# Keeping the last Strassen operand of the FFN output product in SBUF, and a longer wait inside the gated norm of the SSD branch

A Trainium2 kernel in Tile, reviewed for correctness before it was run.

## The reference

~~~python
import math
import jax, jax.numpy as jnp
from jax import lax
import numpy as np
D_MODEL = 1024
BATCH = 1
SEQ = 1024
DEPTH = 1
DEC_BATCH = 8
DEC_SEQ = 8
PAST_LEN = 8192
PAGE_SIZE = 128
D_FF = 2816
POOL_WINDOWS = (2, 4, 8, 16)
N_POOL_GROUPS = 4
POOL_WIDTH = D_MODEL
POOL_GROUP = POOL_WIDTH // N_POOL_GROUPS
POOL_HIST = 16 - 1
SSD_EXPAND = 2
D_INNER = SSD_EXPAND * D_MODEL
SSD_HEAD_DIM = 64
N_SSD_HEADS = D_INNER // SSD_HEAD_DIM
N_SSD_GROUPS = 4
HEADS_PER_GROUP = N_SSD_HEADS // N_SSD_GROUPS
D_STATE = 128
CONV_WIDTH = 4
BC_DIM = N_SSD_GROUPS * D_STATE
CONV_DIM = D_INNER + 2 * BC_DIM
CHUNK = 128
N_BRANCHES = 2
IN_PROJ_DIM = POOL_WIDTH + D_INNER + CONV_DIM + N_SSD_HEADS + N_BRANCHES * D_MODEL
EPS = 1e-6
kernel_name = 'hybrid_pool_ssd_macaron_step'
def rmsnorm(x, g):
    xf = x.astype(jnp.float32)
    y = xf * lax.rsqrt(jnp.mean(xf * xf, axis=-1, keepdims=True) + EPS)
    return (y * g.astype(jnp.float32)).astype(x.dtype)
def swiglu(x, w_in, w_out):
    gu = x @ w_in
    g, u = gu[..., :D_FF], gu[..., D_FF:]
    return (jax.nn.silu(g) * u) @ w_out
def pool_mix(u_ext, T, out_pos0, w_group, scale):
    Bsz = u_ext.shape[0]
    f32 = jnp.float32
    uf = u_ext.astype(f32)
    cs = jnp.concatenate([jnp.zeros((Bsz, 1, POOL_WIDTH), f32), jnp.cumsum(uf, axis=1)], axis=1)
    pos = out_pos0 + jnp.arange(T)
    means = []
    for gi, w in enumerate(POOL_WINDOWS):
        c0, c1 = gi * POOL_GROUP, (gi + 1) * POOL_GROUP
        s = cs[:, POOL_HIST + 1:, c0:c1] - cs[:, POOL_HIST + 1 - w:POOL_HIST + 1 - w + T, c0:c1]
        cnt = jnp.minimum(pos + 1, w).astype(f32)
        means.append(s / cnt[None, :, None])
    d = jnp.concatenate(means, axis=-1) - uf[:, POOL_HIST:]
    d = d.astype(u_ext.dtype).reshape(Bsz, T, N_POOL_GROUPS, POOL_GROUP)
    y = jnp.einsum('btgc,gcd->btgd', d, w_group).reshape(Bsz, T, POOL_WIDTH)
    return y * scale
def causal_conv(xbc, hist, w, b):
    T = xbc.shape[1]
    xp = jnp.concatenate([hist, xbc], axis=1)
    y = b + xp[:, 0:T] * w[0]
    for k in range(1, CONV_WIDTH):
        y = y + xp[:, k:k + T] * w[k]
    return jax.nn.silu(y), xp[:, -(CONV_WIDTH - 1):]
def ssd_scan(x, dt, A, bm, cm, h0):
    f32 = jnp.float32
    Bsz, T = x.shape[0], x.shape[1]
    L = min(CHUNK, T)
    pad = (-T) % L
    if pad:
        padf = lambda a: jnp.pad(a, [(0, 0), (0, pad)] + [(0, 0)] * (a.ndim - 2))
        x, dt, bm, cm = padf(x), padf(dt), padf(bm), padf(cm)
    Tp = T + pad
    nc = Tp // L
    G, R, P, N = N_SSD_GROUPS, HEADS_PER_GROUP, SSD_HEAD_DIM, D_STATE
    xr = x.astype(f32).reshape(Bsz, nc, L, G, R, P)
    dtr = dt.astype(f32).reshape(Bsz, nc, L, G, R)
    br = bm.astype(f32).reshape(Bsz, nc, L, G, N)
    cr = cm.astype(f32).reshape(Bsz, nc, L, G, N)
    a_cs = jnp.cumsum(dtr * A.reshape(G, R), axis=2)
    xdt = xr * dtr[..., None]
    acs_t = jnp.moveaxis(a_cs, 2, -1)
    causal = jnp.tril(jnp.ones((L, L), dtype=bool))
    seg = jnp.where(causal, acs_t[..., :, None] - acs_t[..., None, :], -jnp.inf)
    decay = jnp.exp(seg)
    cb = jnp.einsum('bclgn,bcsgn->bcgls', cr, br)
    y_diag = jnp.einsum('bcgrls,bcsgrp->bclgrp', cb[:, :, :, None] * decay, xdt)
    decay_end = jnp.exp(a_cs[:, :, -1:] - a_cs)
    st = jnp.einsum('bclgn,bclgr,bclgrp->bcgrpn', br, decay_end, xdt)
    chunk_decay = jnp.exp(a_cs[:, :, -1])
    def step(h, inp):
        s_c, d_c = inp
        return h * d_c[..., None, None] + s_c, h
    h_last, h_prev = lax.scan(step, h0.astype(f32).reshape(Bsz, G, R, P, N),
                              (jnp.moveaxis(st, 1, 0), jnp.moveaxis(chunk_decay, 1, 0)))
    h_prev = jnp.moveaxis(h_prev, 0, 1)
    y_off = jnp.einsum('bclgn,bcgrpn,bclgr->bclgrp', cr, h_prev, jnp.exp(a_cs))
    y = (y_diag + y_off).reshape(Bsz, Tp, N_SSD_HEADS, P)[:, :T]
    return y, h_last.reshape(Bsz, N_SSD_HEADS, P, N)
def token_mixing(hn, pool_hist, out_pos0, conv_hist, ssm_h0, w_in, pool_w_group, pool_scale,
                 pool_w_out, conv_w, conv_b, dt_bias, a_log, d_skip, ssd_norm, ssd_w_out, w_o):
    f32 = jnp.float32
    Bsz, T, _ = hn.shape
    proj = hn @ w_in
    s1 = POOL_WIDTH
    s2 = s1 + D_INNER
    s3 = s2 + CONV_DIM
    s4 = s3 + N_SSD_HEADS
    u, z, xbc, dt_raw, gate_logits = (proj[..., :s1], proj[..., s1:s2], proj[..., s2:s3],
                                      proj[..., s3:s4], proj[..., s4:])
    u_ext = jnp.concatenate([pool_hist.astype(u.dtype), u], axis=1)
    branch_pool = pool_mix(u_ext, T, out_pos0, pool_w_group, pool_scale) @ pool_w_out
    new_pool = u_ext[:, -POOL_HIST:]
    xbc_c, new_conv = causal_conv(xbc, conv_hist.astype(xbc.dtype), conv_w, conv_b)
    xs = xbc_c[..., :D_INNER].reshape(Bsz, T, N_SSD_HEADS, SSD_HEAD_DIM)
    bm = xbc_c[..., D_INNER:D_INNER + BC_DIM].reshape(Bsz, T, N_SSD_GROUPS, D_STATE)
    cm = xbc_c[..., D_INNER + BC_DIM:].reshape(Bsz, T, N_SSD_GROUPS, D_STATE)
    dt = jax.nn.softplus(dt_raw.astype(f32) + dt_bias.astype(f32))
    A = -jnp.exp(a_log.astype(f32))
    y, new_ssm = ssd_scan(xs, dt, A, bm, cm, ssm_h0)
    y = y + d_skip.astype(f32)[:, None] * xs.astype(f32)
    yg = (y.reshape(Bsz, T, D_INNER) * jax.nn.silu(z.astype(f32)))
    yg = yg.reshape(Bsz, T, N_SSD_GROUPS, D_INNER // N_SSD_GROUPS)
    yg = yg * lax.rsqrt(jnp.mean(yg * yg, axis=-1, keepdims=True) + EPS)
    y = (yg.reshape(Bsz, T, D_INNER) * ssd_norm.astype(f32)).astype(hn.dtype)
    branch_ssd = y @ ssd_w_out
    gates = jax.nn.sigmoid(gate_logits.astype(f32)).reshape(Bsz, T, N_BRANCHES, D_MODEL)
    merged = (gates[:, :, 0] * branch_pool.astype(f32) + gates[:, :, 1] * branch_ssd.astype(f32)).astype(hn.dtype)
    return merged @ w_o, new_pool, new_conv, new_ssm
def setup_inputs(seed: int = 0) -> dict:
    key = jax.random.key(seed)
    ks = iter(jax.random.split(key, 32))
    nrm = lambda shape, scale: scale * jax.random.normal(next(ks), shape, jnp.float32)
    gain = lambda shape: 1.0 + nrm(shape, 0.05)
    Lr = DEPTH
    x_prompt = nrm((BATCH, SEQ, D_MODEL), 1.0)
    x_sample = nrm((DEC_BATCH, DEC_SEQ, D_MODEL), 1.0)
    state_pool = nrm((Lr, DEC_BATCH, POOL_HIST, POOL_WIDTH), 1.0)
    state_conv = nrm((Lr, DEC_BATCH, CONV_WIDTH - 1, CONV_DIM), 1.0)
    state_ssm = nrm((Lr, DEC_BATCH, N_SSD_HEADS, SSD_HEAD_DIM, D_STATE), 0.5)
    norm_ffn1 = gain((Lr, D_MODEL))
    ffn1_w_in = nrm((Lr, D_MODEL, 2 * D_FF), D_MODEL ** -0.5)
    ffn1_w_out = nrm((Lr, D_FF, D_MODEL), D_FF ** -0.5)
    norm_mix = gain((Lr, D_MODEL))
    w_in = nrm((Lr, D_MODEL, IN_PROJ_DIM), D_MODEL ** -0.5)
    pool_w_group = nrm((Lr, N_POOL_GROUPS, POOL_GROUP, POOL_GROUP), POOL_GROUP ** -0.5)
    pool_scale = gain((Lr, POOL_WIDTH))
    pool_w_out = nrm((Lr, POOL_WIDTH, D_MODEL), POOL_WIDTH ** -0.5)
    conv_w = nrm((Lr, CONV_WIDTH, CONV_DIM), CONV_WIDTH ** -0.5)
    conv_b = nrm((Lr, CONV_DIM), 0.02)
    dt0 = jnp.exp(jax.random.uniform(next(ks), (Lr, N_SSD_HEADS), jnp.float32,
                                     minval=math.log(1e-3), maxval=math.log(1e-1)))
    dt_bias = dt0 + jnp.log(-jnp.expm1(-dt0))
    a_log = jnp.log(jax.random.uniform(next(ks), (Lr, N_SSD_HEADS), jnp.float32, minval=1.0, maxval=16.0))
    d_skip = gain((Lr, N_SSD_HEADS))
    ssd_norm = gain((Lr, D_INNER))
    ssd_w_out = nrm((Lr, D_INNER, D_MODEL), D_INNER ** -0.5)
    w_o = nrm((Lr, D_MODEL, D_MODEL), D_MODEL ** -0.5)
    norm_ffn2 = gain((Lr, D_MODEL))
    ffn2_w_in = nrm((Lr, D_MODEL, 2 * D_FF), D_MODEL ** -0.5)
    ffn2_w_out = nrm((Lr, D_FF, D_MODEL), D_FF ** -0.5)
    norm_final = gain((D_MODEL,))
    return {'x_prompt': x_prompt, 'x_sample': x_sample, 'state_pool': state_pool,
            'state_conv': state_conv, 'state_ssm': state_ssm, 'norm_ffn1': norm_ffn1,
            'ffn1_w_in': ffn1_w_in, 'ffn1_w_out': ffn1_w_out, 'norm_mix': norm_mix, 'w_in': w_in,
            'pool_w_group': pool_w_group, 'pool_scale': pool_scale, 'pool_w_out': pool_w_out,
            'conv_w': conv_w, 'conv_b': conv_b, 'dt_bias': dt_bias, 'a_log': a_log,
            'd_skip': d_skip, 'ssd_norm': ssd_norm, 'ssd_w_out': ssd_w_out, 'w_o': w_o,
            'norm_ffn2': norm_ffn2, 'ffn2_w_in': ffn2_w_in, 'ffn2_w_out': ffn2_w_out,
            'norm_final': norm_final}
def reference(x_prompt, x_sample, state_pool, state_conv, state_ssm, norm_ffn1, ffn1_w_in,
              ffn1_w_out, norm_mix, w_in, pool_w_group, pool_scale, pool_w_out, conv_w, conv_b,
              dt_bias, a_log, d_skip, ssd_norm, ssd_w_out, w_o, norm_ffn2, ffn2_w_in,
              ffn2_w_out, norm_final):
    def layer(x, pool_hist, out_pos0, conv_hist, h0, l):
        x = x + 0.5 * swiglu(rmsnorm(x, norm_ffn1[l]), ffn1_w_in[l], ffn1_w_out[l])
        mix, new_pool, new_conv, new_ssm = token_mixing(
            rmsnorm(x, norm_mix[l]), pool_hist, out_pos0, conv_hist, h0, w_in[l], pool_w_group[l],
            pool_scale[l], pool_w_out[l], conv_w[l], conv_b[l], dt_bias[l], a_log[l], d_skip[l],
            ssd_norm[l], ssd_w_out[l], w_o[l])
        x = x + mix
        x = x + 0.5 * swiglu(rmsnorm(x, norm_ffn2[l]), ffn2_w_in[l], ffn2_w_out[l])
        return x, new_pool, new_conv, new_ssm
    xp, xs = x_prompt, x_sample
    pp, cp, sp, ps, cs, ss = [], [], [], [], [], []
    for l in range(DEPTH):
        xp, a, b, c = layer(xp, jnp.zeros((BATCH, POOL_HIST, POOL_WIDTH), xp.dtype), 0,
                            jnp.zeros((BATCH, CONV_WIDTH - 1, CONV_DIM), xp.dtype),
                            jnp.zeros((BATCH, N_SSD_HEADS, SSD_HEAD_DIM, D_STATE), jnp.float32), l)
        pp.append(a); cp.append(b); sp.append(c)
        xs, d, e, f = layer(xs, state_pool[l], PAST_LEN, state_conv[l], state_ssm[l], l)
        ps.append(d); cs.append(e); ss.append(f)
    y_prompt = rmsnorm(xp, norm_final)
    y_sample = rmsnorm(xs, norm_final)
    return (y_prompt, y_sample, jnp.stack(pp), jnp.stack(cp), jnp.stack(sp),
            jnp.stack(ps), jnp.stack(cs), jnp.stack(ss))
_drawn_inputs = setup_inputs
def setup_inputs(seed=0):
    import zlib
    import numpy as np
    out = dict(_drawn_inputs(seed))
    spreads = {}
    factors = {'pool_scale': 2.941, 'd_skip': 22.967, 'norm_ffn2': 3.301, 'ssd_norm': 2.734}
    for name, (base, spread) in spreads.items():
        noise = np.random.default_rng([zlib.crc32(name.encode()), seed]).standard_normal(out[name].shape)
        drawn = base * np.exp(spread * noise) if base else spread * noise
        out[name] = __import__('jax').numpy.asarray(drawn.astype(out[name].dtype))
    for name, factor in factors.items():
        out[name] = (out[name] * factor).astype(out[name].dtype)
    return out
~~~

## The kernel before

This version passed the check below.

Parts that the change does not touch are left out, as marked.

~~~python
from contextlib import ExitStack
import concourse.bass as bass
import concourse.tile as tile
from concourse import mybir
from concourse.masks import make_identity
from concourse._compat import with_exitstack
F32 = mybir.dt.float32
F32R = mybir.dt.float32r
I32 = mybir.dt.int32
AF = mybir.ActivationFunctionType
ALU = mybir.AluOpType
P = 128
D = 1024
KD = D // P
FF = 2816
NFF = FF // P
SEQ = 1024
NB, NT = 8, 8
NS = NB * NT
EPS = 1e-6
HIST = 15
CH = 128
NH, NG, HPG, HD, DS = 32, 4, 8, 64, 128
CONVD = 3072
OFF_U, OFF_Z, OFF_X, OFF_B, OFF_C = 0, 1024, 3072, 5120, 5632
OFF_DT, OFF_G0, OFF_G1 = 6144, 6176, 7200
HALVES = (0, 1)
NTOK = (512, 576)
PIECES = (((0, 512),), ((0, 288), (288, 576)), ((0, 256),), ((256, 576),))
HALF_OF = (0, 1, 1, 1)
NPAIR = (256, 288)
N_ACT, N_PAIR, N_BIG, N_PD = 42, 8, 3, 4
N_RAW, N_W = 6, 3
N_FX, N_S, N_PDF = 17, 4, 6
N_PLAIN, N_APART = (3, 2), 1
N_GATE = (6, 4)
PRODUCTS = (("1", 0), ("2", 1), ("6", 0), ("5", 2), ("7", 0), ("3", 2), ("4", 0))
N_FP = 4
STEP = (5.0, 3.8)
STEP_S = 1.0
POST, RIPE = 1.0, 3.0
GP = (1.5, 1.2)
HN_AT, HN_PACE, HN_R = 3.0, 3.0, 2.0
MP = 2.0
R_WAIT0 = 3.5
R_WAIT = 0.5
F_Y = 0.5
X1_AT = 4.0
T_AT, T_PACE = 2.0, 1.5
TURN_AT, CONST_AT = 60.0, 40.0
HP, HP_ST, HP_EV, HP_SC = 40, 0, 60, 80
SETS = (((0,), (1, 2), (3,)), ((0, 1), (2,), (3,)))
N_LEAD = (3, 1)
PART_AT, PART_W, PART_PACE = 20.0, 6.0, 3.0
NKK, NQ, NA = NFF // 2, 272, 32
# ... lines 56 to 61 left out
IN_PAIRS = "457"
RES2 = {2: (0, (4, 5, 6, 7)), 3: (0, (0, 1, 2, 3)), 4: (1, (0, 1, 2, 3)), 5: (1, (4, 5, 6, 7))}
X_AT, X_PACE, X_LAG, X_LAG_END = 2.0, 1.6, 6, 4
RES_PACE = 3.0
SUM_PACE = 1.5
# ... lines 67 to 76 left out
):
    nc = tc.nc
    V, S, T, G = nc.vector, nc.scalar, nc.tensor, nc.gpsimd
    dma = nc.sync.dma_start
    cp = ctx.enter_context(tc.tile_pool(name="const", bufs=1))
    sp = ctx.enter_context(tc.tile_pool(name="work", bufs=2))
    dp = ctx.enter_context(tc.tile_pool(name="dram", bufs=1, space=bass.MemoryType.DRAM))
# ... lines 84 to 87 left out
    def act(shape=(P, 576), dt=F32, name="a"):
        return sp.tile(list(shape), dt, tag="act", bufs=N_ACT, name=nm(name))
    def pair(n, name="hl"):
        t = sp.tile([P, 2, 576], F32R, tag="pair", bufs=N_PAIR, name=nm(name))
        return t[:, 0, :n], t[:, 1, :n], t
    stage = {}
    def open_stage(name, npd):
        st = ExitStack()
        stage["p"] = st.enter_context(tc.tile_pool(name=name, bufs=2))
        stage["ps"] = st.enter_context(tc.tile_pool(name=name + "_psum", bufs=8, space=bass.MemoryType.PSUM))
        stage["npd"], stage["name"] = npd, name
        return st
    def big(dt=F32, name="b"):
        return stage["p"].tile([P, 4, 576], dt, tag="big", bufs=N_BIG, name=nm(name))
    def small(shape, name="s", bufs=2, dt=F32, pool=None):
        return (pool or stage["p"]).tile(list(shape), dt, tag=name, bufs=bufs, name=nm(name))
    def fx(dt=F32, name="x"):
        if stage["name"] == "mix":
            return act((P, 576), dt, name)
        return stage["p"].tile([P, 592], dt, tag="fx", bufs=N_FX, name=nm(name))
    def psum(tag="ps", name="ps"):
        npd = stage["npd"]
        return stage["ps"].tile([P, 512], F32, tag=tag, bufs=npd if tag == "pd" else 8 - npd, name=nm(name))
# ... lines 111 to 131 left out
    def hold_back(d):
        for c in chains:
            c.due += d
    def finish(c):
        while not c.done:
            c.step()
# ... lines 138 to 149 left out
    def const(shape, src, name):
        t = cp.tile(list(shape), F32, tag=name, name=name)
        nc.scalar.dma_start(t, src)
        return t
    ident = cp.tile([P, P], F32, tag="ident", name="ident")
    make_identity(nc, ident)
    ones = cp.tile([P, P], F32, tag="ones", name="ones")
    G.memset(ones, 1.0)
    mhalf = cp.tile([P, 8], F32, tag="mhalf", name="mhalf")
# ... lines 159 to 174 left out
    cols = cp.tile([P, nr], F32, tag="cols", name="cols")
# ... lines 176 to 186 left out
    tri = cp.tile([P, P], F32, tag="tri", name="tri")
    strict = cp.tile([P, P], F32, tag="strict", name="strict")
    tri_s = cp.tile([NS, NS], F32, tag="tri_s", name="tri_s")
    strict_s = cp.tile([NS, NS], F32, tag="strict_s", name="strict_s")
    bsel = cp.tile([NS, NB], F32, tag="bsel", name="bsel")
    bsel3 = cp.tile([96, 4], F32, tag="bsel3", name="bsel3")
    invcnt = cp.tile([P, 16], F32, tag="invcnt", name="invcnt")
    dtb = cp.tile([NH, 1], F32, tag="dtb", name="dtb")
    Abc = cp.tile([P, NH], F32, tag="Abc", name="Abc")
    Dcol = cp.tile([P, 16], F32, tag="Dcol", name="Dcol")
    hp = [0]
    late = []
    def load_consts():
        yield from load_cols(nr0, nr1)
        yield from load_cols(nr1, nr)
        for t, src in ((tri, c_tri), (strict, c_strict), (tri_s, c_tri_s), (strict_s, c_strict_s), (bsel, c_bsel),
                       (invcnt, c_invcnt.partition_broadcast(P)), (dtb, dt_bias[0].rearrange("(h o) -> h o", o=1)),
# ... lines 204 to 206 left out
        dsk = d_skip[0].rearrange("(q h) -> h q", h=2)
        for hh in range(2):
            hold(Dcol[hh * HD :], late[1][hh * HD : hh * HD + 1, 0, :1])
            dma(Dcol[hh * HD : (hh + 1) * HD, :], dsk[hh].partition_broadcast(HD))
        for i in range(3):
            hold(bsel3[i * 32 :], late[1][i * 32 : i * 32 + 1, 0, :1])
# ... lines 213 to 216 left out
    xspill = [[dp.tile([P, NTOK[h]], F32, tag=f"xs{h}_{m}", name=f"xspill{h}_{m}") for m in range(KD)] for h in HALVES]
    accd = [[dp.tile([P, NTOK[h]], F32, tag=f"ac{h}_{m}", name=f"accd{h}_{m}") for m in range(KD)] for h in HALVES]
    acs_d = [dp.tile([4, NH, CH], F32, tag=f"acsd{h}", name=f"acsd{h}") for h in HALVES]
    eac_d = [dp.tile([4, NH, CH], F32, tag=f"eacd{h}", name=f"eacd{h}") for h in HALVES]
    acs_sd = dp.tile([NH, NS], F32, tag="acssd", name="acssd")
    cd_sd = dp.tile([NH, NB], F32, tag="cdsd", name="cdsd")
    dtd_sd = dp.tile([NS, NH], F32, tag="dtdsd", name="dtdsd")
    def spill(name, n):
        return [[dp.tile([P, NTOK[h]], F32, tag=f"{name}{h}_{k}", name=f"{name}{h}_{k}") for k in range(n)] for h in HALVES]
    convd, zd, gd, dhd, dld = (spill(*a) for a in (("cv", 24), ("zd", 16), ("gd", 16), ("dh", KD), ("dl", KD)))
    xnd = [dp.tile([P, NTOK[0]], F32, tag=f"xn{k}", name=f"xnd{k}") for k in range(KD)]
    dtp = [dp.tile([P, 576], F32, tag=f"dtp{h}", name=f"dtp{h}") for h in HALVES]
# ... lines 229 to 231 left out
    def load_w(w, k0, nk, c0, ncol=P, behind=None, keep=False):
        if (k0, c0) in ahead:
            return ahead.pop((k0, c0))
        if (w.tensor.name, k0, c0) in parted:
            nth[0] += 1
            out = []
            for t, src in zip(("wh", "wl"), parted[w.tensor.name, k0, c0]):
                if nth[0] % 2:
                    o = sp.tile([P, 4 * P], F32, tag="wraw", bufs=N_RAW, name=nm(t)).bitcast(F32R)
                else:
                    o = sp.tile([P, 4 * P], F32R, tag=t, bufs=N_W, name=nm(t))
# ... lines 243 to 246 left out
        raw, wh, wl = (sp.tile([P, 4 * P], d, tag=t, bufs=n, name=nm(t))[:, : nk * ncol]
# ... lines 248 to 252 left out
        with tc.high_priority(hp[0]):
            S.activation(wh, raw, AF.Copy)
            V.tensor_tensor(wl, raw, wh.bitcast(F32), op=ALU.subtract)
        if keep:
            to = [dp.tile([P, nk * P], F32, tag=nm("part"), name=nm("part")) for _ in range(2)]
# ... lines 258 to 262 left out
    def part(w, chunks, wait=PART_W, pace=PART_PACE):
        for k0, nk, c0 in chunks:
            t = fx(name="pr")[:, : nk * P]
            dma(t.rearrange("p (k c) -> p k c", c=P),
                w[k0 * P : (k0 + nk) * P, c0 : c0 + P].rearrange("(k p) c -> p k c", p=P))
            yield wait
            a = fx(F32R, "ph")[:, : nk * P]
            split(t, a, t.bitcast(F32R))
            yield 2.0
            to = [dp.tile([P, nk * P], F32, tag=nm("part"), name=nm("part")) for _ in range(2)]
            dma(to[0], a.bitcast(F32))
            dma(to[1], t)
            parted[w.tensor.name, k0, c0] = to
            yield max(pace - 2.0, 0.5)
    def products(out, Wh, Wl, kk, cs, xs, k, nk):
        for ps_, (W, lo_) in enumerate(((Wh, False), (Wh, True), (Wl, False))):
            for (h, fh, fl), pts in zip(xs, out):
                X = (fl if lo_ else fh)[k]
                for pt, (a, b) in zip(pts, PIECES[h]):
                    mm(pt[:, : b - a], W[:, kk, cs], X[:, a:b],
                       start=(k == 0 and ps_ == 0), stop=(k == nk - 1 and ps_ == 2))
    def banks(xs, tag, name):
        return [[psum(tag, name) for _ in PIECES[x[0]]] for x in xs]
    def dense(w, rk0, nk, c0, xs, tag="pd", name="pd", keep=False):
        out = banks(xs, tag, name)
        for kb in range(0, nk, 4):
            n4 = min(4, nk - kb)
            wh, wl = load_w(w, rk0 + kb, n4, c0, keep=keep and xs[0][0] == 0)
            for kk in range(n4):
                products(out, wh, wl, kk, slice(0, P), xs, kb + kk, nk)
                tick()
        return out
# ... lines 295 to 297 left out
            out = banks(xs, tags[j], name)
            for k in range(2):
                products(out, wh, wl, k, slice(j * P, (j + 1) * P), xs, k, 2)
            yield out
            tick()
    def split(src, hi, lo, scale=1.0):
        S.activation(hi, src, AF.Identity, scale=scale)
        if isinstance(scale, float) and scale == 1.0:
            V.tensor_tensor(lo, src, hi.bitcast(F32), op=ALU.subtract)
        else:
            V.scalar_tensor_tensor(lo, src, scale, hi.bitcast(F32), op0=ALU.mult, op1=ALU.subtract)
    def rsqrt(r, ss):
        G.tensor_tensor(r, ss, mhalf[: ss.shape[0], : ss.shape[1]], op=ALU.pow)
    def along(out, r, i, n=P):
        tr(out, r[:n, i : i + 1].broadcast_to([n, P]), ident[:n, :n])
    def rstd(tiles, h, count, out, pace=1.0):
        N = NTOK[h]
        nch = 4 + h
        s = act((P, N), name="ssq")
        for i, x in enumerate(tiles):
            if i == 0:
                S.activation(s, x, AF.Square)
            else:
                q = act((P, N), name="sq")
                S.activation(q, x, AF.Square)
                V.tensor_tensor(s, s, q, op=ALU.add)
            if i % 2:
                yield pace
        yield 2.0 * max(pace, 0.75)
        pt = psum("ps", "pss")
        for c in range(nch):
            n = P if c < 4 else NS
            mm(pt[:n, c : c + 1], s[:, c * P : c * P + n], ones[:, 0:1])
        sm = small((P, 3, 5), "rsm", 2, pool=sp)
        v = sm[:, 2, :nch]
        if h == 1:
            G.memset(sm[:, 2, 4:5], 1.0)
        V.tensor_scalar(sm[:, 2, :4], pt[:, :4], 1.0 / count, EPS, op0=ALU.mult, op1=ALU.add)
        if h == 1:
            V.tensor_scalar(sm[:NS, 2, 4:5], pt[:NS, 4:5], 1.0 / count, EPS, op0=ALU.mult, op1=ALU.add)
        rsqrt(sm[:, 0, :nch], v)
        yield R_WAIT0
        r = act((P, N), name="r")
        pr = psum("ps", "prb")
        for c in range(4):
            along(pr[:, c * P : (c + 1) * P], sm[:, 0], c)
        S.copy(r[:, :512], pr)
        if h == 1:
            along(pt[:, 64:128], sm[:, 0], 4, NS)
            S.copy(r[:, 512:], pt[:, 64:128])
        yield R_WAIT
        out.append(r)
        yield 1.5
    def scaled(out, pts, h, r):
        for pt, (a, b) in zip(pts, PIECES[h]):
            V.tensor_tensor(out[:, a:b], pt[:, : b - a], r[:, a:b], op=ALU.mult)
    def func(out, pts, h, f, scale=1.0):
        for pt, (a, b) in zip(pts, PIECES[h]):
            S.activation(out[:, a:b], pt[:, : b - a], f, scale=scale)
    def wino_weights(w, ka, kb, nk, ca, cb, raws=None):
# ... lines 358 to 360 left out
        def add(a, b, op, name):
            t = stage["p"].tile([P, 4 * P], F32, tag="wsum", bufs=N_S, name=nm(name))[:, : nk * P]
# ... lines 363 to 365 left out
        def parts(a):
            wh, wl = (sp.tile([P, 4 * P], F32R, tag=t, bufs=N_W, name=nm(t))[:, : nk * P] for t in ("wh", "wl"))
            with tc.high_priority(hp[0]):
                S.activation(wh, a, AF.Copy)
                V.tensor_tensor(wl, a, wh.bitcast(F32), op=ALU.subtract)
            return wh.rearrange("p (k c) -> p k c", c=P), wl.rearrange("p (k c) -> p k c", c=P)
        yield parts(a11)
        yield parts(a12)
        s1 = add(a21, a22, ALU.add, "s1")
        s2 = add(s1, a11, ALU.subtract, "s2")
        yield parts(s2)
        yield parts(s1)
        s3 = add(a11, a21, ALU.subtract, "s3")
        yield parts(s3)
        s4 = add(a12, s2, ALU.subtract, "s4")
        yield parts(s4)
        yield parts(a22)
    def wino_raw(w, ka, kb, nk, ca, cb):
        out = []
        for k0, c0 in ((ka, ca), (kb, ca), (ka, cb), (kb, cb)):
            raw = sp.tile([P, 4 * P], F32, tag="wraw", bufs=N_RAW, name=nm("wraw"))[:, : nk * P]
# ... lines 387 to 389 left out
    def wino(weights, nk, xs, after, beside=True):
        banks = [[None] * 3 for _ in xs]
        for (p, b), (wh, wl) in zip(PRODUCTS, weights):
            for i, (h, X) in enumerate(xs):
# ... lines 394 to 412 left out
                tick()
    def combine(h, xn, hi, lo, hl, X, pace):
        n = NPAIR[h]
        f, s_ = slice(0, n), slice(n, 2 * n)
# ... lines 417 to 420 left out
        def sub(out, a, b):
            G.tensor_tensor(out, a, b, op=ALU.subtract)
        def put(src, p, a=None, b=None):
            both = None
# ... lines 425 to 428 left out
            S.activation(a, src, AF.Copy)
            V.tensor_tensor(b, src, a.bitcast(F32), op=ALU.subtract)
            X[p].append((a, b) if h else both)
        for i in range(4):
# ... lines 433 to 437 left out
            put(a[:, s_], "5")
            yield pace
            sub(a[:, f], t2, a[:, f])
            sub(b[:, f], b[:, f], t2)
            put(a[:, f], "7")
            yield pace
        yield None
        for i in range(4):
            put(xn[4 + i][:, f], "4", hi[i][:, s_], lo[i][:, s_])
            if h == 0:
                X["4"][i] = hl[i][:, :, s_]
            yield pace
    def ffn_in(wi, ff, xs):
        out = {}
        def after0(p, i, bk):
            A, B, C = bk
# ... lines 454 to 486 left out
        def after(p, i, bk):
# ... lines 488 to 491 left out
            A, B, C = (b[:, :n] if b is not None else None for b in bk)
# ... lines 493 to 516 left out
    def ffn_in_plain(wi, ff, x):
        h = x[0]
        g = fx(name="g")
        pg, pu = banks([x], "pd", "pg")[0], banks([x], "pd", "pu")[0]
        for kb in (0, 4):
            ws = [load_w(wi, kb, 4, c0 + ff * P) for c0 in (0, FF)]
            for kk in range(4):
                for pts, (wh, wl) in zip((pg, pu), ws):
                    products([pts], wh, wl, kk, slice(0, P), [x], kb + kk, KD)
                    tick()
        func(g, pg, h, AF.Silu)
        for pt, (a, b) in zip(pu, PIECES[h]):
            V.tensor_tensor(g[:, a:b], g[:, a:b], pt[:, : b - a], op=ALU.mult)
        dma(hdram[h][ff], g[:, : NTOK[h]])
        produced(ff, h, g, True)
    made, summing = {}, []
    def produced(ff, h, g, spilled=False):
        made[ff, h] = None if spilled else g
        kk, odd = divmod(ff, 2)
        if odd:
            if h == 1:
                dma(xq["5"][kk], g[:, NA : NA + 2 * NQ])
        elif h == 0:
            dma(xq["2"][kk][:, :512], g[:, :512])
        else:
            dma(xq["2"][kk][:, 512 : 512 + NA], g[:, :NA])
        if odd and all((2 * kk + i, q) in made for i in range(2) for q in HALVES):
            summing.append(start(sums(kk), SUM_PACE))
    def sums(kk):
        t = {}
        for i in range(2):
            for h in HALVES:
                g = made.pop((2 * kk + i, h))
                if g is None:
                    g = fx(name="gr")
                    dma(g[:, : NTOK[h]], hdram[h][2 * kk + i])
                    yield 2.0
                t[i, h] = g
        late_ = []
        e0, e1, o0, o1 = t[0, 0], t[0, 1], t[1, 0], t[1, 1]
        a, s, b0, b1, n = slice(0, 512), slice(512, 512 + NA), slice(NA, NA + 512), slice(NA + 512, 2 * NA + 512), 2 * NQ
        def both(p, out, x0, x1, y, op):
            G.tensor_tensor(out[:, a], x0[:, a], y[:, b0], op=op)
            G.tensor_tensor(out[:, s], x1[:, :NA], y[:, b1], op=op)
            late_.append((xq[p][kk], out[:, :n]))
        def keep():
            while len(late_) > 1:
                dma(*late_.pop(0))
        both("7", fx(name="s7"), o0, o1, o1, ALU.add)
        yield SUM_PACE
        G.tensor_tensor(o0[:, a], o0[:, a], e0[:, a], op=ALU.subtract)
        G.tensor_tensor(o0[:, s], o1[:, :NA], e1[:, :NA], op=ALU.subtract)
        late_.append((xq["4"][kk], o0[:, :n]))
        yield SUM_PACE
        keep()
        both("6", fx(name="s6"), e0, e1, e1, ALU.add)
        yield SUM_PACE
        keep()
        both("1", fx(name="s1"), e0, e1, o1, ALU.add)
        yield SUM_PACE
        keep()
        G.tensor_tensor(e1[:, NA : NA + n], e1[:, NA : NA + n], o1[:, NA : NA + n], op=ALU.subtract)
        late_.append((xq["3"][kk], e1[:, NA : NA + n]))
        yield SUM_PACE
        keep()
        yield SUM_PACE
        dma(*late_.pop(0))
    def operands(prep, plain):
        X, behind = [{}, {}], []
        for h in HALVES:
            finish(prep[h][0])
            x = prep[h][1][0]
            gen = combine(h, x[3], x[1], x[2], x[4], X[h], T_PACE)
# ... lines 590 to 597 left out
        for c in behind:
            finish(c)
        return X
    def ffn(wi, wo, prep, after, half=None, side=None):
# ... lines 602 to 604 left out
        X = operands(prep, plain)
# ... lines 606 to 614 left out
        if side:
            finish(side)
        second(wo, after, half)
    def second_weights(wo, p, kp, n2, m0):
        raws = []
        for x, y in BLOCKS2[p]:
            raw = sp.tile([P, 4 * P], F32, tag="wraw", bufs=N_RAW, name=nm("wraw"))[:, : n2 * 2 * P]
# ... lines 622 to 625 left out
        with tc.high_priority(hp[0]):
            if len(raws) > 1:
                s = stage["p"].tile([P, 4 * P], F32, tag="wsum", bufs=N_S, name=nm("ws"))[:, : n2 * 2 * P]
                G.tensor_tensor(s, raws[0], raws[1], op=ALU.subtract if p in MINUS2 else ALU.add)
            else:
                s = raws[0]
            nth[0] += len(raws) == 1
            if len(raws) > 1 or nth[0] % 5 < 3:
                wh, wl = (sp.tile([P, 4 * P], F32R, tag=t, bufs=N_W, name=nm(t))[:, : n2 * 2 * P] for t in ("wh", "wl"))
            else:
                wh, wl = (stage["p"].tile([P, 4 * P], F32R, tag="wsum", bufs=N_S, name=nm(t))[:, : n2 * 2 * P] for t in ("wh", "wl"))
            S.activation(wh, s, AF.Copy)
            V.tensor_tensor(wl, s, wh.bitcast(F32), op=ALU.subtract)
        return [t.rearrange("p (k c) -> p k c", c=2 * P) for t in (wh, wl)]
    def second(wo, after, half):
        X, C, touched = {p: [] for p in ORDER2}, {}, set()
        n = 2 * NQ
        def fetch_x(p, kks, pace, lag=X_LAG):
            loaded = []
            def part_x(t, a):
                S.activation(a[:, :n], t[:, :n], AF.Identity)
                V.tensor_tensor(t[:, :n].bitcast(F32R), t[:, :n], a[:, :n].bitcast(F32), op=ALU.subtract)
                X[p].append((a, t.bitcast(F32R)))
            for kk in kks:
                if p in IN_PAIRS and kk < N_PAIR:
                    a, t, _ = pair(576, "hp")
                    t = t.bitcast(F32)
                else:
                    t, a = act((P, 576), F32, "hr"), act((P, 576), F32R, "hh")
                dma(t[:, :n], xq[p][kk])
                loaded.append((t, a))
                if len(loaded) > lag:
                    part_x(*loaded.pop(0))
                yield pace
            while loaded:
                part_x(*loaded.pop(0))
                yield pace
        def residual(h, ms):
            loaded = []
            for m in ms + (None,):
                if m is not None:
# ... lines 667 to 670 left out
                    if len(loaded) < 2:
                        continue
                m_, t = loaded.pop(0)
                o = C[m_, h][:, : NTOK[h]]
                V.tensor_tensor(o, o, t, op=ALU.add)
                yield RES_PACE
        def add(pt, m, side, c, sign):
# ... lines 678 to 684 left out
            for h, at, of, w in to:
# ... lines 686 to 691 left out
                V.scalar_tensor_tensor(o, pt[:, of : of + w], 0.5 * sign, o, op0=ALU.mult, op1=ALU.add)
        finish(start(fetch_x(ORDER2[0], range(NKK - 1), 0.0)))
        ahead = []
        for at, p in enumerate(ORDER2):
            if at + 1 < len(ORDER2):
                last = at + 2 == len(ORDER2)
                ahead.append(start(fetch_x(ORDER2[at + 1], range(NKK), *((1.4, X_LAG_END) if last else (X_PACE, X_LAG))),
                                   15.0 if last else X_AT if at else 6.0))
            if at in RES2:
                res = start(residual(*RES2[at]), 3.0)
            for m0 in (0, 2):
                pts = [[psum("ps" if j and m0 and at < 5 else "pd", "po") for _ in range(2)] for j in range(2)]
                kps = [(kp,) for kp in range(0, NKK, 2)]
                if at >= 5:
                    kps = [kps[0] + kps[1]] + kps[2:-2] + [kps[-2] + kps[-1]]
                for run in kps:
                    W2 = [(kp, min(2, NKK - kp), second_weights(wo, p, kp, min(2, NKK - kp), m0)) for kp in run]
                    for j in range(2):
                        for kp, n2, W in W2:
                            for k in range(n2):
                                while len(X[p]) <= kp + k:
                                    ahead[at - 1].step()
                                xh, xl = X[p][kp + k]
                                for i, (w, x) in enumerate(((0, xh), (0, xl), (1, xh))):
                                    for c in range(2):
                                        mm(pts[j][c][:, :NQ], W[w][:, k, j * P : (j + 1) * P], x[:, c * NQ : (c + 1) * NQ],
                                           start=kp + k == 0 and i == 0, stop=kp + k == NKK - 1 and i == 2)
                                tick()
                    if at == 0 and m0 == 0 and run[0] == 2:
                        while summing:
                            finish(summing.pop())
                        finish(start(fetch_x(p, range(NKK - 1, NKK), 0.0)))
                with tc.high_priority(HP_EV):
                    for j in range(2):
                        for c in range(2):
                            for y, side, sign in INTO2[p]:
                                add(pts[j][c], 4 * y + m0 + j, side, c, sign)
            if at in RES2:
                finish(res)
            if p == "7":
                after(0, [C[m, 0] for m in range(KD)])
            if p == "3" and half:
                half(1, [C[m, 1] for m in range(KD)])
        after(1, [C[m, 1] for m in range(KD)])
    def rest(c, gen):
        finish(c)
        yield from gen
    xq = {p: [dp.tile([P, 2 * NQ], F32, tag=f"xq{p}_{k}", name=f"xq{p}_{k}") for k in range(NKK)] for p in ORDER2}
    hdram = [[dp.tile([P, NTOK[h]], F32, tag=f"hd{h}_{k}", name=f"hd{h}_{k}") for k in range(NFF)] for h in HALVES]
# ... lines 741 to 745 left out
    def load_x(h, out):
        N = NTOK[h]
# ... lines 748 to 782 left out
        for k in range(KD):
# ... lines 784 to 791 left out
            if h == 1:
                ps_ = pq[:, k * NS : (k + 1) * NS]
                S.activation(x[:, 512:N], ps_, AF.Copy, scale=g)
                V.tensor_scalar_mul(a[:, 512:N], ps_, g)
            (G if k % 2 else V).tensor_tensor(b[:, :N], x[:, :N], a[:, :N].bitcast(F32), op=ALU.subtract)
            hi[k], lo[k], xn[k], hl[k] = a, b, x, both
            yield 0.9
# ... lines 799 to 814 left out
    def norm_parts(xt, h, gi, out, pace=1.0, away=None, pace_r=None):
        N = NTOK[h]
        rr = []
        yield from rstd([t[:, :N] for t in xt], h, D, rr, pace_r or pace)
        hi, lo, xn, hl = [], [], [], []
        for k in range(KD):
            x = fx(name="xn") if k >= 4 and not away else act((P, 576), name="xn")
            a, b, both = (act((P, 576), F32R, "hi"), act((P, 576), F32R, "lo"), None) if h else pair(576)
            V.scalar_tensor_tensor(x[:, :N], xt[k][:, :N], cols[:, gi + k : gi + k + 1], rr[0], op0=ALU.mult, op1=ALU.mult)
            split(x[:, :N], a[:, :N], b[:, :N])
            hi.append(a)
            lo.append(b)
            xn.append(x)
            hl.append(both)
            yield pace
            if away:
                dma(away[k], x[:, :N])
# ... lines 832 to 834 left out
    def after1(h, xt):
# ... lines 836 to 843 left out
        if h == 1:
            finish(prep1m[0][0])
            _, hi, lo, _, hl = prep1m[0][1][0]
            xn = [fx(name="xn") if k >= 4 else act((P, 576), name="xn") for k in range(KD)]
# ... lines 848 to 851 left out
    def mix_dt(h, xs):
        N = NTOK[h]
# ... lines 854 to 857 left out
        for pt, (a, b) in zip(pd, PIECES[h]):
            S.activation(dfm[:, a:b], pt[:NH, : b - a], AF.Identity, bias=dtb)
        def chain():
            yield 8
# ... lines 862 to 926 left out
    uhist = cp.tile([P, KD, HIST], F32, tag="uhist", name="uhist")
    chist = cp.tile([P, 24, 3], F32, tag="chist", name="chist")
    W = w_in[0]
    BASE = {"c": OFF_X, "u": OFF_U, "z": OFF_Z, "g": OFF_G0}
    BEFORE = {"c": 3, "u": HIST, "z": 0, "g": 0}
# ... lines 932 to 942 left out
    def post_conv(h, ct, raw, new):
        N = NTOK[h]
# ... lines 945 to 965 left out
    def post_u(h, k, raw, smp):
        N = NTOK[h]
# ... lines 968 to 1011 left out
    def done(kind, i, h, raw):
        H, N = BEFORE[kind], NTOK[h]
# ... lines 1014 to 1064 left out
    def proj_pair(kind, ia, ib, xs):
# ... lines 1066 to 1083 left out
        def after(p, i, bk):
# ... lines 1085 to 1093 left out
            A, B, C = bk
# ... lines 1095 to 1100 left out
        def leave(p, h, n, o, af, as_, bf, bs, *bk):
            A, B, C = (x[:, :n] if x is not None else None for x in bk)
# ... lines 1103 to 1117 left out
    def in_proj(prep):
# ... lines 1119 to 1127 left out
        X = operands(prep, plain)
# ... lines 1129 to 1248 left out
    def sample_part(g, i, xr, dtd3):
# ... lines 1250 to 1259 left out
        S.activation(B3, pb[:96, :P], AF.Copy)
        V.tensor_tensor(B3[64:96], pb[64:96, :P], B3[64:96].bitcast(F32), op=ALU.subtract)
        bb = act((P, 4, P), F32R, "bblk")[:96]
        V.tensor_tensor(bb, B3.bitcast(F32).unsqueeze(1).broadcast_to([96, 4, P]),
                        bsel3.unsqueeze(2).broadcast_to([96, 4, P]), op=ALU.mult)
        return X3, bb
    def ssd_a(h, g, c, Bf, Cf, xs4, dts, h0s):
        dt, acs, dtd, cd, cdp = dts
        smp = c == 4
        L = NS if smp else CH
# ... lines 1270 to 1285 left out
        if not smp:
            pairs_ = eac_d[h][c, g * HPG : (g + 1) * HPG].rearrange("(q h) l -> h q l", h=2)
            for hh in range(2):
                dma(ea[hh * HD : (hh + 1) * HD], pairs_[hh].partition_broadcast(HD))
        if smp:
            xrs = spread(Bf, xs4)
# ... lines 1292 to 1322 left out
        for q, ab in enumerate(abs_):
            av = ab.rearrange("p (q h) l -> p q h l", h=2)
            ev = ea[:, q * (hq // 2) : (q + 1) * (hq // 2), :]
            for hh in range(2 if smp else 0):
                S.activation(ev[hh * HD : (hh + 1) * HD], av[hh * HD : (hh + 1) * HD, :, hh, :], AF.Exp)
            for i in range(hq):
                S.activation(ab[:L, i, :], ab[:L, i, :], AF.Relu, bias=acs[:L, hc + q * hq + i : hc + q * hq + i + 1], scale=-1.0)
# ... lines 1330 to 1332 left out
    UNITS = [(pr, bh) for bh in range(2) for pr in range(4)]
    def load_state(g, u):
# ... lines 1335 to 1337 left out
        return t
    def ssd_b(h, g, c, a, hold, Cf, y4, dts, h0s):
        dt, acs, dtd, cd, cdp = dts
        abs_, xp, xd, ea, btok, L, tok = a
        smp = c == 4
        hc = c * NH + g * HPG
        hcs = slice(hc, hc + HPG)
        ysl = y4[:, :, tok]
        first = h == 0 and c == 0
        if smp:
# ... lines 1348 to 1357 left out
            for i, (pr, bh) in enumerate(units):
                if i + 3 < len(units):
                    h0s[i + 3] = load_state(g, units[i + 3])
                hTs[pr], h0 = turn(h0s[i]), h0s.pop(i)
                gp = g * 4 + pr
                for b in range(4):
# ... lines 1364 to 1391 left out
        for i in range(HPG):
            m_ = abs_[i // abs_[0].shape[1]][:L, i % abs_[0].shape[1], :]
            hh = slice((i % 2) * HD, (i % 2 + 1) * HD)
            mm(py[hh, (i // 2) * L : (i // 2 + 1) * L], xp[:L, i * HD : (i + 1) * HD], m_)
        pyv = py[:, : 4 * L].rearrange("p (q l) -> p q l", l=L)
        if first:
# ... lines 1398 to 1422 left out
    def ssd_group(h, g, Bf, Cf, xs4, dts, zs, behind=None):
        y4 = xs4
        prev, h0s = None, {}
        step = STEP[h]
        for c in range(4 + h):
# ... lines 1428 to 1437 left out
            if prev:
                prev += (ssd_st(h, g, *prev, dts),)
            a = yield from ga
            yield step
            if prev:
                yield from ssd_b(h, g, *prev, Cf, y4, dts, h0s)
            prev = (c, a)
        yield step
        yield from ssd_b(h, g, *prev, ssd_st(h, g, *prev, dts), Cf, y4, dts, h0s)
        if h == 1:
            pt = psum("ps", "pfin")
            for j in range(4):
                tr(pt[:, j * P : (j + 1) * P], hstate[g][:, j * P : (j + 1) * P], ident)
            fo = act((P, 512), name="fin")
            S.copy(fo, pt)
            dma(new_ssm_p[0, 0, g * HPG : (g + 1) * HPG].rearrange("(q h) p n -> (h p) q n", h=2),
                fo.rearrange("p (q n) -> p q n", n=P))
    def gating(h, g, y4, zs, out):
        N = NTOK[h]
        for j in range(4):
            (G if j % 2 and (h, g) != (1, NG - 1) else V).tensor_tensor(y4[:, j, :N], y4[:, j, :N], zs[j], op=ALU.mult)
            yield GP[0]
        rr = []
        yield from rstd([y4[:, j, :N] for j in range(4)], h, 512, rr, GP[0])
        while h * NG + g - 2 >= freed[0]:
            yield 1.0
        yh, yl = [], []
        for j in range(4):
            a, b, _ = pair(N, "yhl")
            V.tensor_tensor(y4[:, j, :N], y4[:, j, :N], rr[0], op=ALU.mult)
            split(y4[:, j, :N], a, b, cols[:, i_sn + g * 4 + j : i_sn + g * 4 + j + 1])
            yh.append(a)
            yl.append(b)
            yield GP[1]
        out.append((h, yh, yl))
        yield 7
    freed = [0]
    def fetch(h, g):
        N = NTOK[h]
# ... lines 1477 to 1483 left out
    def fetch_dts(h):
# ... lines 1485 to 1488 left out
        if h == 1:
# ... lines 1490 to 1493 left out
            csrc = cd_sd.rearrange("(q h) b -> h q b", h=2)
            for hh in range(2):
                dma(cdp[hh * HD : (hh + 1) * HD], csrc[hh].partition_broadcast(HD))
        return [t[:, :n], t[:, 160 : 160 + n], t[:, 320:448], t[:, 448:576], (cdp, dtd3)]
    gated = {}
    def scan():
        todo = [(h, g) for h in HALVES for g in range(NG)]
        dts = [fetch_dts(0)]
        cur = fetch(*todo[0])
        for i, (h, g) in enumerate(todo):
# ... lines 1504 to 1511 left out
            yn, zs = [], []
            yield from ssd_group(h, g, *cur, dts[h], zs, None if i else ahead_g)
            gated[h, g] = start(gating(h, g, cur[2], zs, yn), GP[1]), yn
            cur = nxt[0] if nxt else None
    cs = start(scan())
    cs.step()
    def scanned(h, g):
        while (h, g) not in gated:
            cs.step()
        finish(gated[h, g][0])
        return gated[h, g][1][0]
    def ynorm(h, gs):
        ys = [scanned(h, g) for g in gs]
        return h, sum((y[1] for y in ys), []), sum((y[2] for y in ys), [])
    def merge_head(h, acc, left):
        N, t1, count = NTOK[h], [None] * KD, [0]
        def run():
            for m in range(KD):
# ... lines 1530 to 1536 left out
                G.tensor_tensor(acc[m], acc[m], ac, op=ALU.add)
                count[0] += 1
        return start(run(), MP), t1, count
    def ssd_out(h, gs, acc, left):
        lead = N_LEAD[h] if len(gs) > 1 else 1
        for ms in (tuple(range(lead)),) + tuple((m,) for m in range(lead, KD)):
            pbs = [banks([(h,)], "pd", "pso")[0] for _ in ms]
            for i, g in enumerate(gs):
                _, yh, yl = scanned(h, g)
                before_ = [None] * (4 * i)
                for m, pb in zip(ms, pbs):
                    wh, wl = load_w(ssd_w_out[0], g * 4, 4, m * P)
                    for kk in range(4):
                        products([pb], wh, wl, kk, slice(0, P), [(h, before_ + yh, before_ + yl)], 4 * i + kk, 4 * len(gs))
                        tick()
            for m, pb in zip(ms, pbs):
# ... lines 1553 to 1562 left out
    def merge(h, gs, acc, first):
        N = NTOK[h]
# ... lines 1565 to 1581 left out
    def out_proj(h, mh, ml):
        N = NTOK[h]
        out = []
        for ms in ((0, 1),) + tuple((m,) for m in range(2, KD)):
# ... lines 1586 to 1591 left out
            for kb in (0, 4):
                for m, pts in zip(ms, po):
                    wh, wl = load_w(w_o[0], kb, 4, m * P)
                    for kk in range(4):
                        products([pts], wh, wl, kk, slice(0, P), [(h, mh, ml)], kb + kk, KD)
                        tick()
            for m, pts, x_ in zip(ms, po, xs):
# ... lines 1599 to 1623 left out
    st = open_stage("ffn2", N_PDF)
    finish(c)
    prep2.append(((lambda o: (start(norm_parts(x1, 1, i_g2, o, 0.5), 0.5), o)))([]))
    nfb = []
# ... lines 1628 to 1695 left out
_INS = ['x_prompt', 'x_sample', 'state_pool', 'state_conv', 'state_ssm', 'norm_ffn1', 'ffn1_w_in',
# ... lines 1697 to 1699 left out
_OUTS = [((1, 1024, 1024), 'float32'), ((8, 8, 1024), 'float32'), ((1, 1, 15, 1024), 'float32'),
# ... lines 1701 to 1714 left out
def kernel(**inputs):
# ... lines 1716 to 1723 left out
    for name, a in named:
        arrays[f"in_{name}_dram"] = a
        args.append(nc.dram_tensor(f"in_{name}_dram", a.shape, _mybir.dt.from_np(a.dtype), kind="ExternalInput").ap())
    for i, (shape, dtype) in enumerate(_OUTS):
        dt = _mybir.dt.from_np(_np.dtype(dtype))
        args.append(nc.dram_tensor(f"out_{i}_dram", shape, dt, kind="ExternalOutput").ap())
# ... lines 1730 to 1734 left out
~~~

## The change

The second FFN matmul begins with product "4", and its last K-tile used to be written to DRAM by `sums` and fetched back while the tensor engine waited. The new version leaves that tile in SBUF, passes it through the list `kept`, and splits it into its F32R high and low parts directly. Separately, `rstd` gains a `wait` argument, so the gated norm of all but the last SSD group leaves more time between the GpSimd `pow` and the transposes that need its result. Both edits aim to remove stalls without changing any value.

~~~diff
--- before.py
+++ after.py
@@ -309,9 +309,9 @@
     def rsqrt(r, ss):
         G.tensor_tensor(r, ss, mhalf[: ss.shape[0], : ss.shape[1]], op=ALU.pow)
     def along(out, r, i, n=P):
         tr(out, r[:n, i : i + 1].broadcast_to([n, P]), ident[:n, :n])
-    def rstd(tiles, h, count, out, pace=1.0):
+    def rstd(tiles, h, count, out, pace=1.0, wait=R_WAIT0):
         N = NTOK[h]
         nch = 4 + h
         s = act((P, N), name="ssq")
         for i, x in enumerate(tiles):
@@ -335,9 +335,9 @@
         V.tensor_scalar(sm[:, 2, :4], pt[:, :4], 1.0 / count, EPS, op0=ALU.mult, op1=ALU.add)
         if h == 1:
             V.tensor_scalar(sm[:NS, 2, 4:5], pt[:NS, 4:5], 1.0 / count, EPS, op0=ALU.mult, op1=ALU.add)
         rsqrt(sm[:, 0, :nch], v)
-        yield R_WAIT0
+        yield wait
         r = act((P, N), name="r")
         pr = psum("ps", "prb")
         for c in range(4):
             along(pr[:, c * P : (c + 1) * P], sm[:, 0], c)
@@ -528,9 +528,9 @@
         for pt, (a, b) in zip(pu, PIECES[h]):
             V.tensor_tensor(g[:, a:b], g[:, a:b], pt[:, : b - a], op=ALU.mult)
         dma(hdram[h][ff], g[:, : NTOK[h]])
         produced(ff, h, g, True)
-    made, summing = {}, []
+    made, summing, kept = {}, [], []
     def produced(ff, h, g, spilled=False):
         made[ff, h] = None if spilled else g
         kk, odd = divmod(ff, 2)
         if odd:
@@ -567,9 +567,12 @@
         G.tensor_tensor(o0[:, a], o0[:, a], e0[:, a], op=ALU.subtract)
         G.tensor_tensor(o0[:, s], o1[:, :NA], e1[:, :NA], op=ALU.subtract)
         late_.append((xq["4"][kk], o0[:, :n]))
         yield SUM_PACE
-        keep()
+        if kk < NKK - 1:
+            keep()
+        else:
+            kept.append(late_.pop()[1])
         both("6", fx(name="s6"), e0, e1, e1, ALU.add)
         yield SUM_PACE
         keep()
         both("1", fx(name="s1"), e0, e1, o1, ALU.add)
@@ -719,9 +722,13 @@
                                 tick()
                     if at == 0 and m0 == 0 and run[0] == 2:
                         while summing:
                             finish(summing.pop())
-                        finish(start(fetch_x(p, range(NKK - 1, NKK), 0.0)))
+                        t, a = kept.pop(), act((P, 576), F32R, "hh")
+                        S.activation(a[:, :n], t, AF.Identity)
+                        b = act((P, 576), F32R, "hr")
+                        V.tensor_tensor(b[:, :n], t, a[:, :n].bitcast(F32), op=ALU.subtract)
+                        X[p].append((a, b))
                 with tc.high_priority(HP_EV):
                     for j in range(2):
                         for c in range(2):
                             for y, side, sign in INTO2[p]:
@@ -1457,9 +1464,9 @@
         for j in range(4):
             (G if j % 2 and (h, g) != (1, NG - 1) else V).tensor_tensor(y4[:, j, :N], y4[:, j, :N], zs[j], op=ALU.mult)
             yield GP[0]
         rr = []
-        yield from rstd([y4[:, j, :N] for j in range(4)], h, 512, rr, GP[0])
+        yield from rstd([y4[:, j, :N] for j in range(4)], h, 512, rr, GP[0], R_WAIT0 if g == NG - 1 else 8.0)
         while h * NG + g - 2 >= freed[0]:
             yield 1.0
         yh, yl = [], []
         for j in range(4):
~~~

## The check

The check is the build for the chip, then a run in the instruction-level simulator with its race detector on. The run must end, and the outputs must be finite and agree with the reference within bounds. The ways it can end:

A. it passes
B. a data race: two accesses to the same memory (SBUF, PSUM or DRAM) that nothing orders, a PSUM bank conflict among them
C. a semaphore race: a wait that different increments can meet, or an increment or clear that is not ordered with a wait and can change what the wait sees
D. deadlock or hang: instructions wait on each other for ever, whether the build finds the cycle, the simulator stops, or the run times out
E. NaN or inf turns up in an output or on the way
F. wrong values: finite, but they differ from the reference by more than the check allows
G. a read of memory that was never written or still holds another tile's data, or an access out of bounds
H. the build refuses the kernel: no space, an operand or instruction that the hardware rules do not allow, or a check of the builder such as low-precision accumulation
I. the chip stops the program with an error

## The review, before the run

**The kept tile, bookkeeping.** For kk = 10, `late_` holds "7" then "4" when the new branch runs, so `kept.append(late_.pop()[1])` takes `o0[:, :n]`.

"7" stays queued. The `keep()` after "6" sends "7", the one after "1" sends "6", and the one after "3" sends "1". The final `dma(*late_.pop(0))` sends "3". No other write to `xq` is lost.

There is one append per FFN (`NKK` = 11) and one `kept.pop()`. The pop follows `while summing: finish(summing.pop())`, so the list cannot be empty.

**Is the first product "4"?** The definition of `ORDER2` is hidden, and `X[p].append((a, b))` is right only if `ORDER2[0]` is "4".
- The sums are plain Strassen operands: "4" is o0 − e0, "2" is e0 and "5" is o1.
- `after(0, …)` at "7" needs 1, 2, 4, 5 and 7 finished, which puts "7" at index 4 or later; the natural place is index 4.
- - `IN_PAIRS = "457"` with eight pair slots suggests that those three are non-adjacent, which would put "4" and "5" at 0 and 2.
- "5" is stored already in `produced` and would not need `finish(summing.pop())` before its last tile. That points to "4" first.

**DRAM.** `xq["4"][10]` is now never written. Its only reader was the removed `fetch_x(p, range(NKK - 1, NKK), 0.0)`; the opening fetch stops at `range(NKK - 1)`. Untouched DRAM tiles appear to be harmless already: `hdram` is declared for every ff, and the only visible store into it is in `ffn_in_plain`.

**Ordering.** GpSimd writes all 544 columns of `o0` (0:512 and 512:544). ScalarE and VectorE read it through tile accesses, so Tile inserts the waits. Nothing in `sums` writes `o0` afterwards: "6", "1" and "3" use e0, e1 and o1.

**Slots.** The old path took two `act` tiles for kk = 10, since kk ≥ `N_PAIR`. The new path takes `hh` and `hr`, also two, at the same place in the code.

For `fx`, sums(10) now peaks at six live tiles (e0, e1, o0, o1, s7, s6) instead of five, against 17. No later ff pair adds tiles at that point. The results in `C` are first written by `add`, after the split. No slot cycle follows.

**Operands.** `a` and `b` are F32R tiles written with 544 columns, and the matmuls read `c * NQ` up to 544. The Identity-and-subtract pair matches `split`. The local names `t`, `a`, `b` collide with nothing visible; `n` is still `2 * NQ`. `X[p]` has ten entries before the append, and index 10 is first read at kp = 10, after run 2.

**The longer wait.** This changes emission order only. What lives across it is `sm` (two `rsm` slots), `y4` (three `big` slots) and, for h = 1, the PSUM tile `pt`, because `along(pt[:, 64:128], …)` follows.

The mix stage has 8 − 4 = 4 "ps" banks. At resumption `pt` and `pr` are live, plus probably one held by the scan between `ssd_st` and `ssd_b`, giving three. A scan step that needs three of its own beside `pt` would still fit.

Two gating chains should not both be inside this wait. A group spans four or five chunks of several ticks each, far more than 8. When the main thread steps only the scan, it has already finished the previous group's gating. The last group keeps `R_WAIT0`.

**Numerics.** The DRAM round trip was an exact fp32 copy, so skipping it leaves the values unchanged.

**Least trusted place.** The h = 1 hold of `pt` over 8 ticks instead of 3.5, since the PSUM use of `ssd_a` and `ssd_b` is partly hidden. An overrun there would be a slot deadlock at build. The inferred `ORDER2[0]` comes second, and would show as wrong values.

Chances: A 0.81, B 0.02, C 0.01, D 0.07, E 0.01, F 0.03, G 0.02, H 0.02, I 0.01.

Forecast: A.

## The result

The version passed the check.

## An earlier try

An earlier version of this change produced NaN or inf:

~~~text
NonfiniteError: xq7_10_330 has 69632 nan elements, 100%
~~~

From that version to this one:

~~~diff
--- before.py
+++ after.py
@@ -304,19 +304,19 @@
         S.activation(hi, src, AF.Identity, scale=scale)
         if isinstance(scale, float) and scale == 1.0:
             V.tensor_tensor(lo, src, hi.bitcast(F32), op=ALU.subtract)
         else:
             V.scalar_tensor_tensor(lo, src, scale, hi.bitcast(F32), op0=ALU.mult, op1=ALU.subtract)
     def rsqrt(r, ss):
         G.tensor_tensor(r, ss, mhalf[: ss.shape[0], : ss.shape[1]], op=ALU.pow)
     def along(out, r, i, n=P):
         tr(out, r[:n, i : i + 1].broadcast_to([n, P]), ident[:n, :n])
-    def rstd(tiles, h, count, out, pace=1.0):
+    def rstd(tiles, h, count, out, pace=1.0, wait=R_WAIT0):
         N = NTOK[h]
         nch = 4 + h
         s = act((P, N), name="ssq")
         for i, x in enumerate(tiles):
             if i == 0:
                 S.activation(s, x, AF.Square)
             else:
                 q = act((P, N), name="sq")
                 S.activation(q, x, AF.Square)
@@ -330,19 +330,19 @@
             mm(pt[:n, c : c + 1], s[:, c * P : c * P + n], ones[:, 0:1])
         sm = small((P, 3, 5), "rsm", 2, pool=sp)
         v = sm[:, 2, :nch]
         if h == 1:
             G.memset(sm[:, 2, 4:5], 1.0)
         V.tensor_scalar(sm[:, 2, :4], pt[:, :4], 1.0 / count, EPS, op0=ALU.mult, op1=ALU.add)
         if h == 1:
             V.tensor_scalar(sm[:NS, 2, 4:5], pt[:NS, 4:5], 1.0 / count, EPS, op0=ALU.mult, op1=ALU.add)
         rsqrt(sm[:, 0, :nch], v)
-        yield R_WAIT0
+        yield wait
         r = act((P, N), name="r")
         pr = psum("ps", "prb")
         for c in range(4):
             along(pr[:, c * P : (c + 1) * P], sm[:, 0], c)
         S.copy(r[:, :512], pr)
         if h == 1:
             along(pt[:, 64:128], sm[:, 0], 4, NS)
             S.copy(r[:, 512:], pt[:, 64:128])
         yield R_WAIT
@@ -565,19 +565,19 @@
         both("7", fx(name="s7"), o0, o1, o1, ALU.add)
         yield SUM_PACE
         G.tensor_tensor(o0[:, a], o0[:, a], e0[:, a], op=ALU.subtract)
         G.tensor_tensor(o0[:, s], o1[:, :NA], e1[:, :NA], op=ALU.subtract)
         late_.append((xq["4"][kk], o0[:, :n]))
         yield SUM_PACE
         if kk < NKK - 1:
             keep()
         else:
-            kept.append(late_.pop(0)[1])
+            kept.append(late_.pop()[1])
         both("6", fx(name="s6"), e0, e1, e1, ALU.add)
         yield SUM_PACE
         keep()
         both("1", fx(name="s1"), e0, e1, o1, ALU.add)
         yield SUM_PACE
         keep()
         G.tensor_tensor(e1[:, NA : NA + n], e1[:, NA : NA + n], o1[:, NA : NA + n], op=ALU.subtract)
         late_.append((xq["3"][kk], e1[:, NA : NA + n]))
         yield SUM_PACE
@@ -1459,19 +1459,19 @@
             S.copy(fo, pt)
             dma(new_ssm_p[0, 0, g * HPG : (g + 1) * HPG].rearrange("(q h) p n -> (h p) q n", h=2),
                 fo.rearrange("p (q n) -> p q n", n=P))
     def gating(h, g, y4, zs, out):
         N = NTOK[h]
         for j in range(4):
             (G if j % 2 and (h, g) != (1, NG - 1) else V).tensor_tensor(y4[:, j, :N], y4[:, j, :N], zs[j], op=ALU.mult)
             yield GP[0]
         rr = []
-        yield from rstd([y4[:, j, :N] for j in range(4)], h, 512, rr, GP[0])
+        yield from rstd([y4[:, j, :N] for j in range(4)], h, 512, rr, GP[0], R_WAIT0 if g == NG - 1 else 8.0)
         while h * NG + g - 2 >= freed[0]:
             yield 1.0
         yh, yl = [], []
         for j in range(4):
             a, b, _ = pair(N, "yhl")
             V.tensor_tensor(y4[:, j, :N], y4[:, j, :N], rr[0], op=ALU.mult)
             split(y4[:, j, :N], a, b, cols[:, i_sn + g * 4 + j : i_sn + g * 4 + j + 1])
             yh.append(a)
             yl.append(b)
~~~

## Which parts matter

Each of these was run through the same check:

- the change without its part at lines 339 to 339 (from `yield R_WAIT0`) of the kernel before: passed the check

## Why

**The hold-back in `sums(10)`.** The order of entries in `late_` carries this change. When the new branch runs for kk = 10, `both("7", …)` has queued "7", and `late_.append((xq["4"][kk], o0[:, :n]))` has queued "4" behind it.

`kept.append(late_.pop()[1])` removes the last entry, which is "4". The `keep()` after "6" then stores "7", the one after "1" stores "6", and the one after "3" stores "1". The final `dma(*late_.pop(0))` stores "3". Every tile that is still fetched has its store.

**The earlier try decides how narrow this is.** It had `kept.append(late_.pop(0)[1])`, which removes "7". Counting the same steps, "4", "6", "1" and "3" were stored and "7" never was.

The tool reported `xq7_10_330 has 69632 nan elements, 100%`. That count is 128 × 544, exactly one `[P, 2 * NQ]` tile at index 10 of "7". The s7 tile would also have been used as the last operand of "4", but the run stopped on the NaN, so that wrong value was never seen. The fix in this part is one argument of `pop`.

**`xq["4"][10]` is never written and never read.** The opening `fetch_x(ORDER2[0], range(NKK - 1), 0.0)` covers indices 0 to 9, and the fetch of index 10 was deleted. Unwritten DRAM is NaN here, as the earlier try shows, so a leftover reader would have surfaced. A store that is dropped must lose its reader in the same edit.

**`ORDER2[0]` must be "4".** Its definition is left out. If "4" came later, its prefetch over `range(NKK)` would read the unwritten tile and give NaN, and the first product would take the wrong operand. The pass excludes that.

**Order and lifetime of the kept tile.** GpSimd writes columns 0:512 and 512:544 of `o0`, then ScalarE reads `t` and VectorE reads `t` and `a`. All go through tile accesses, so Tile places the waits, and the slot is held until the last reader. After that point "6", "1" and "3" use only e0, e1 and o1, so nothing overwrites `o0`.

`kept.pop()` follows `while summing: finish(summing.pop())`, so the entry exists. Taking it before that loop could pop from an empty list (not run).

**Position in `X["4"]`.** Ten pairs are present before the append. Index 10 is first used at kp = 10, after the run that starts at kp = 2. The new path takes two `act` tiles, as the fetch did for kk ≥ `N_PAIR`.

**Numerics.** The removed round trip copied fp32 to DRAM and back. The split is still Identity into F32R and a subtraction, so the matmuls get the same operands.

**The longer wait.** `yield wait` changes only when the code after `rsqrt` in that chain is emitted, from the transposes on. For h = 1 it keeps PSUM tile `pt` live longer, and `sm` stays in one of two `rsm` slots. The build and run passed with the wait of 8.0, and they also passed with the line-339 part removed, which puts every wait back to `R_WAIT0`. So the wait is not needed for the pass and does not break it.

**Not settled.** How many banks or slots are spare during the wait of 8 is not shown, and a larger value was not run. No timing is shown, so whether either edit saves time is open.

## On a chip

The pass does not show that the removed DRAM trip or the longer wait saves time on a chip; the Trainium skill (DMA: Bandwidth & Descriptors) gives a fixed cost of about 2 µs per transfer, beside the time for the bytes, which is a reason to expect some gain but not a measurement of it. The NaN that exposed the earlier slip comes from the simulator's fill, and what a chip would read from that unwritten DRAM tile rests on nothing shown.

## The review in hindsight

The forecast was right. The deciding step was the trace of `late_` at kk = 10: `"7" stays queued`, followed by naming which call stores each of the four remaining tiles. Apart from the longer wait, which it lacked, the earlier try differed at exactly that `pop`, and it failed on "7", the first tile the trace follows.

The inference that `ORDER2[0]` is "4" held as well. It reached this from `IN_PAIRS`, from the place of "7" and from the need to finish `summing` first. One consequence was put incompletely: a wrong `ORDER2[0]` "would show as wrong values", but the later prefetch of "4" would also read the unwritten `xq["4"][10]`, so NaN was the likelier first sign, and the visible `range(NKK)` shows it.

The place it trusted least, `pt` held over 8 ticks, gave no trouble. Its bank count contained a "probably" and remains an estimate, because the passing runs do not report free banks.

## What to carry to other kernels

When an entry is pulled out of a queue of delayed stores, write down the queue's contents at that moment and follow each remaining entry to the call that stores it; the first and the last entry are different tiles. When a DRAM store is dropped, find every reader of that tile, later prefetches over the full range included, and check that each is gone. In the simulator, an all-NaN DRAM tile whose count equals one full tile is a reason to look first for a store that never happened, before the arithmetic.
